# A change to a kernel

A Trainium2 kernel in raw Bass. Each change is traced through the code before it is run; then its result is given, and at the end why.

## The inputs

From the reference program:

~~~python
D_MODEL = 1024
BATCH = 1
SEQ = 256
DEPTH = 2
N_EVEN = (DEPTH + 1) // 2
N_ODD = DEPTH // 2
A_WIDTH = D_MODEL // 2
A_GROUP = 128
A_GROUPS = A_WIDTH // A_GROUP
A_CHUNK = 128
LN_EPS = 1e-5
B_WIDTH = D_MODEL // 2
B_HEAD = 64
B_HEADS = B_WIDTH // B_HEAD
LORA_W = 64
LORA_A = 64
LORA_G = 128
GN_EPS = 64e-5
SHIFT_W = 3 * B_WIDTH + LORA_W + LORA_A + LORA_G
EVEN_IN = 2 * A_WIDTH + SHIFT_W
C_HEAD = 64
C_HEADS = D_MODEL // C_HEAD
C_PATTERNS = ((128, 1), (512, 4), (2048, 16))
Q_BLOCK = 128
NEG_INF = -1e30
D_FF = 2816
CONV_WIDTH = 3
RMS_EPS = 1e-6
N_EVEN_2 = (DEPTH + 1) // 2
N_ODD_2 = DEPTH // 2
N_SUB = 3
FFN_RES = 0.5
D_FF_2 = ((8 * D_MODEL // 3 + 127) // 128) * 128
POOL_WINDOWS = (2, 4, 8, 16)
POOL_GROUPS = len(POOL_WINDOWS)
POOL_DIM = D_MODEL // 2
POOL_GROUP_DIM = POOL_DIM // POOL_GROUPS
D_SSM = D_MODEL
SSD_HEADDIM = 64
SSD_HEADS = D_SSM // SSD_HEADDIM
SSD_GROUPS = 2
D_STATE = 128
CONV_K = 4
CONV_DIM = D_SSM + 2 * SSD_GROUPS * D_STATE
def setup_inputs(seed=0):
    out = dict(first_inputs(seed))
    for name, value in second_inputs(seed + 1).items():
        if name != "x":
            out[name + "_2"] = value
    for name, value in third_inputs(seed + 2).items():
        if name != "x":
            out[name + "_3"] = value
    return out
def setup_inputs(seed=0):
    import zlib
    import numpy as np
    out = dict(_drawn_inputs(seed))
    spreads = {}
    factors = {'ev_ln_g': 5.213,
     'ev_ln_b': 4.75,
     'ev_b_s': 3.521,
     'ev_w2': 6.523,
     'ev_a0': 2.914,
     'ev_k_k': 8.0,
     'ev_k_a': 6.025,
     'ev_gn_g': 6.441,
     'ev_gn_b': 5.47,
     'od_norm': 8.0,
     'pool_scale_2': 5.388,
     'ssd_conv_b_2': 6.823,
     'ssd_d_2': 6.97,
     'ssd_norm_g_2': 3.486,
     'mla_q_norm_g_2': 8.0,
     'mla_kv_norm_g_2': 7.605,
     'gla_out_norm_3': 3.205,
     'conv_b_3': 4.033}
    for name, (base, spread) in spreads.items():
        noise = np.random.default_rng([zlib.crc32(name.encode()), seed]).standard_normal(out[name].shape)
        drawn = base * np.exp(spread * noise) if base else spread * noise
        out[name] = jnp.asarray(drawn.astype(out[name].dtype))
    for name, factor in factors.items():
        out[name] = (out[name] * factor).astype(out[name].dtype)
    return out
~~~

## The kernel

This version passes the check below. Parts that the changes do not touch are left out, as marked.

~~~python
from contextlib import ExitStack
import numpy as np
import concourse.bass as bass
from concourse import mybir
F32 = mybir.dt.float32
F32R = mybir.dt.float32r
I32 = mybir.dt.int32
ALU = mybir.AluOpType
ACT = mybir.ActivationFunctionType
P = 128
T = 256
NCH = T // P
D = 1024
KD = D // P
# ... lines 15 to 18 left out
SLOTS = 3
# ... lines 20 to 29 left out
BASE = {}
UNITS = 0
for _n, _k, _c in STREAM:
    BASE[_n] = UNITS
# ... lines 34 to 114 left out
def three_blocks(nc, dram, out, counts):
    S = Steps(counts)
    stack = ExitStack()
    with stack:
# ... lines 119 to 126 left out
        hf = sb("hf", [P, KD, T])
# ... lines 128 to 170 left out
        h_hi = sb("h_hi", [P, KD, T], F32R)
        h_lo = sb("h_lo", [P, KD, T], F32R)
# ... lines 173 to 185 left out
        def after(name):
            return steps[name.split(":")[0]], S.at(name)
        def step(name):
            S.mark(name)
            return steps[name.split(":")[0]], 1
# ... lines 191 to 208 left out
        ones, ident, blk64, tri = C("ones"), C("ident"), C("blk64"), C("tri", 256)
# ... lines 210 to 226 left out
        def lo(dve, n, i=0):
            if not isinstance(i, int) or n < UNITS:
                dve.wait_ge(hi_ready, n + 1 + i * 3)
                dve.tensor_tensor(w_lo[:, n % SLOTS], ring[:, n % SLOTS], w_hi[:, n % SLOTS],
                                  ALU.subtract).then_inc(lo_ready[n % SLOTS], 1)
# ... lines 232 to 241 left out
        def unit_by_kind(pe, n):
# ... lines 243 to 257 left out
            for k in range(KD):
                if n == 0 and k % 2 == 0:
                    pe.wait_ge(*after(f"dve:ev.lo{k // 2}"))
# ... lines 261 to 278 left out
        def a_unit(pe, n, bank, i=0, blocks=2, ks=KD, parts=None, mid=None):
            pe.wait_ge(lo_ready[n % SLOTS], n // SLOTS + 1 + i)
            s = n % SLOTS
            if parts:
# ... lines 283 to 289 left out
                for k in range(ks):
                    if k % 2 == 0:
                        pe.wait_ge(*after(f"dve:{parts}.lo{k // 2}"))
# ... lines 293 to 344 left out
        def norm_act_squares(act, tag, src, kb, eps, ready, dst=0):
            for q, (k, n) in enumerate(square_tiles(tag, kb)):
                for w in ready(q):
                    act.wait_ge(*w)
                act.activation(hf[:, dst + k:dst + k + n], src[:, k:k + n], ACT.Square).then_inc(*step(f"act:{tag}.sq{q}"))
# ... lines 350 to 383 left out
        def keep_warm(pe, n, bank=1, tag=None):
            for _ in range(n):
                if tag == "ev":
                    pe.matmul(ps[bank][:, 0:T], once[:, 0:P], once[:], start=True, stop=True)
                else:
                    pe.matmul(ps[bank][:, 0:T], ones, tri, start=True, stop=True)
# ... lines 390 to 442 left out
        def norm_pe_over(pe, tag):
            over = norm_banks(tag)[1]
            pe.wait_ge(*after(f"dve:{tag}.rstd"))
            for c in range(NCH):
                done = pe.matmul(ps[over][:, c * P:(c + 1) * P], rtok[:, c:c + 1].broadcast_to([P, P]), ident,
# ... lines 448 to 460 left out
        def twice_tables(dve):
            ones_at = twice_w[:].rearrange("p a k b -> p (a k) b")[:, :, 0]
            dve.tensor_copy(ones_at, ones[:, 0:2 * KD])
            for w, name in enumerate(TWICE.values()):
# ... lines 465 to 476 left out
        def norm_dve_parts(dve, tag, src, kb, gain, shift=None, dst=0, split=True, to=None):
            dve.wait_ge(*after(f"pe:{tag}.over"))
            rstd_over = ps[norm_banks(tag)[1]][:, 0:T]
            for k in range(kb):
                dve.scalar_tensor_tensor(out=hf[:, dst + k] if to is None else to[:, k], in0=src[:, k],
                                         scalar=gain(k), in1=rstd_over, op0=ALU.mult,
                                         op1=ALU.mult).then_inc(*step(f"dve:{tag}.h{k}"))
            for q in range(kb // 2 if split else 0):
                dve.wait_ge(*after(f"act:{tag}.hi{2 * q + 1}"))
                k = dst + 2 * q
                if shift is None:
                    done = dve.tensor_tensor(h_lo[:, k:k + 2], hf[:, k:k + 2], h_hi[:, k:k + 2], ALU.subtract)
                else:
                    for j in range(2):
                        done = dve.scalar_tensor_tensor(out=h_lo[:, k + j], in0=hf[:, k + j], scalar=shift(k + j),
                                                        in1=h_hi[:, k + j], op0=ALU.add, op1=ALU.subtract)
                done.then_inc(*step(f"dve:{tag}.lo{q}"))
        DOWN_BANKS = {"dil": (2, 3, 0, 1), "mla": (2, 3, 0, 1)}
        def residual_dve(dve, tag, last_unit, factor=None, between=None):
            if tag in TWICE:
                dve.wait_ge(*after(f"dve:{tag}.re7"))
            for q, (k, n) in enumerate(square_tiles(tag, KD)):
# ... lines 499 to 516 left out
        def b_stage_pe(pe, name, waits, tag, shift=0, begin=0):
            for l in range(begin, count[name]):
# ... lines 519 to 522 left out
                b_unit(pe, BASE[name] + l, 0, lambda kk: e_hi[:, 2 * l + kk - KD] if far else h_hi[:, (2 * l + kk + shift) % KD],
                       lambda kk: e_lo[:, 2 * l + kk - KD] if far else h_lo[:, (2 * l + kk + shift) % KD],
# ... lines 525 to 531 left out
        def b_stage_dve(dve, name, owed=0):
            for l in range(count[name] - owed):
                lo(dve, BASE[name] + l + SLOTS)
# ... lines 535 to 583 left out
        def a_stage_dve(dve, name, ch=None, behind={}):
            groups(dve, name, 0, ch or count[name], lambda n, i: lo(dve, n + SLOTS, i))
            for l in range(ch or count[name], count[name]):
                lo(dve, BASE[name] + l + SLOTS)
# ... lines 588 to 593 left out
        MOD_TURN = {name: [FFN_TURNS * q, FFN_TURNS * max(q - 2, 0)] for q, name in enumerate(MOD_FIRST)}
# ... lines 595 to 686 left out
        def ffn_dve(dve, name):
            f = int(name[3:])
            conv = name in conv_ffns
            def up(m, n, i):
# ... lines 691 to 706 left out
                if m % 2 == 0:
                    lo(dve, n + SLOTS, i)
# ... lines 709 to 715 left out
                if m % 2 == 1 and m < KF - 1:
                    lo(dve, n + SLOTS, i)
                if name in dve_alone:
                    dve.wait_ge(ghi_done, 22 * f + m + 1 + i * 2)
                    dst, src = (g_lo[:, m], g_hi[:, m]) if isinstance(i, int) else (g_lo[:, m + 2 * i], g_hi[:, m + 2 * i])
                    dve.tensor_tensor(dst, gf[:, e], src, ALU.subtract).then_inc(glo_done, 1)
# ... lines 722 to 728 left out
            def down(j, n, i):
                if name in dve_alone and j < 9:
                    lo(dve, n + SLOTS, i)
# ... lines 732 to 738 left out
        def ffn_pool(pool, name):
            f = int(name[3:])
            def up(m, n, i):
                pool.wait_ge(ghi_done, 22 * f + m + 1 + i * 2)
                dst, src = (g_lo[:, m], g_hi[:, m]) if isinstance(i, int) else (g_lo[:, m + 2 * i], g_hi[:, m + 2 * i])
                pool.tensor_tensor(dst, gf[:, m % 2], src, ALU.subtract).then_inc(glo_done, 1)
            def down(j, n, i):
                if j < 9:
                    lo(pool, n + SLOTS, i)
            ffn_order(pool, name, up, down)
        def ffn_pool_owed(pool, n):
            if n < UNITS:
                pool.wait_ge(lo_ready[(n - 1) % SLOTS], (n - 1) // SLOTS + 1)
                lo(pool, n)
        EB, EW = 5632, 9216
        ev_raw = carve(0, 22, T)
# ... lines 755 to 760 stand in the diff
        ev_vtok = carve(EW + 2048, NCH, 512)
        ev_ws = carve(EW + 3072, 4, P)
        ev_ya = carve(EW + 6656, 4, T)
        ev_w2a2 = carve(EW + 4608, 512)
# ... lines 765 to 772 left out
        ev_ar = carve(EW, 4, NCH, 2, P)
        ev_be = carve(EW + 2048, 4, NCH, P)
# ... lines 775 to 777 left out
        ev_bonus = carve(EW + 10752, 4, T)
        ev_m4 = [carve(EW + 6656, 8, 4, P), carve(5120, 8, 4, P)]
        ev_xq, ev_xo, ev_ltc = carve(1024, 16, 2, 64), carve(3072, 16, 64), carve(4096, 16, 64)
        ev_mt = [carve(EW + 6144, 4, 64), carve(EW + 11776, 4, 64)]
        ev_y = hf[:, 0:4].rearrange("p a b -> p (a b)").rearrange("p (m t) -> p m t", m=16)
        halves = [slice(0, 64), slice(64, P)]
# ... lines 784 to 793 left out
        ev_pair, ev_pairT, ev_ident = ev_lc[:, 0:64], ev_lc[:, 384:448], ev_lc[:, 448:512]
        ev_lev = ev_lc[:, 64:384].rearrange("p (l t) -> p l t", l=5)
        tri2 = tri.rearrange("p (e t) -> p e t", e=2)
        omka = sb("omka", [P, 4])
        omu = sb("omu", [P, 14])
        def bank(i, *shape):
            names = "abcde"[:len(shape)]
            return ps[i][:, 0:int(np.prod(shape))].rearrange(
                f"p ({' '.join(names)}) -> p {' '.join(names)}", **dict(zip(names[1:], shape[1:])))
        def by_block(ap, nb):
            return ap.unsqueeze(1).broadcast_to([P, nb, ap.shape[-1]])
        def by_token(ap, n):
            return ap.unsqueeze(len(ap.shape)).broadcast_to([*ap.shape, n])
        def ev_act_loads(act):
            s = load_sem("ev")
# ... lines 809 to 813 left out
            act.dma_start(gb_hot[0:33], dram["c_gla"][0:33, 0:384]).then_inc(load_sem("rel"), 16)
            act.dma_start(gb_rel[0:32], dram["rel_bias"]).then_inc(load_sem("rel"), 16)
            act.dma_start(gb_rel[32:33], dram["const"][0:1, CCOL["ones"]:CCOL["ones"] + 8]).then_inc(load_sem("rel"), 16)
            act.dma_start(ev_rows[0:1], dram["ev_rows"].rearrange("(a p) n -> a p n", a=1)).then_inc(s, 16)
# ... lines 818 to 828 stand in the diff
                                       ALU.mult).then_inc(*step(f"pool:ev.mt{n}"))
            for g in range(4):
                if g == 0:
                    pool.wait_ge(*after("pool:ev.mt19"))
                pool.wait_ge(*after(f"dve:ev.xx5_{g}"))
                copied = pool.tensor_copy(ev_xo[64:P, 4 * g:4 * g + 4], ev_xq[64:P, 4 * g:4 * g + 4, 1])
            copied.then_inc(*step("pool:ev.xo"))
        def ev_pe_early(pe):
            raw, pm = ev_raw, ev_pm
# ... lines 838 to 840 left out
            for l in range(2, EV_UNITS):
                if l == 3:
                    pe.wait_ge(z_free, zbase["ev_in"] + 2)
# ... lines 844 to 851 left out
                if l == 6:
                    pe.wait_ge(load_sem("ev"), 96)
                    pe.wait_ge(*after("act:ev.lora"))
                    pe.wait_ge(*after("dve:ev.xc"))
                    for c in range(NCH):
                        pe.matmul(ps[3 + c][:], pm[0:64, 12, c * P:(c + 1) * P], ev_w2a2[0:64], start=True, stop=False)
                        for b in (2 * c, 2 * c + 1):
                            done = pe.matmul(bank(5 + b // 2, 2, T)[:, b % 2], ev_w2a2[64:128, b * P:(b + 1) * P],
                                             pm[64:128, 12], start=True, stop=True)
# ... lines 861 to 875 left out
                if l == 10:
                    pe.wait_ge(*after("dve:ev.kkm"))
                    for b in range(4):
                        for c in range(NCH):
                            for e in range(2):
                                d = b * P + 64 * e
# ... lines 882 to 897 stand in the diff
            for b in range(4):
# ... lines 899 to 909 stand in the diff
                pe.matmul(ps[3 + c][:], ones[0:1], ev_rows[0:1, 1], start=True, stop=False, skip_group_check=True)
            for c in range(NCH):
                for g in range(4):
# ... lines 913 to 918 stand in the diff
            pe.wait_ge(*after("act:ev.g"))
            pe.wait_ge(*after("dve:ev.p11"))
            for c in range(NCH):
# ... lines 922 to 927 stand in the diff
                for b in range(4):
                    done = pe.transpose(bank((5, 2)[j], 4, P)[:, b], src[:, b, 0], ident)
# ... lines 930 to 959 stand in the diff
                    done = pe.matmul(ps[6][64 * e:64 * e + 64, 64 * h:64 * h + 64], ev_m4[0][:, h, 1, 64 * e:64 * e + 64],
                                     ev_v[:, 0, 64 * h:64 * h + 64], start=h == 0, stop=h == 7, skip_group_check=True)
            done.then_inc(*step("pe:ev.r0"))
            for h in range(0, 8, 2):
                for e in range(2):
                    pe.matmul(bank(7, 4, 64)[64 * e:64 * e + 64, h // 2], ev_m4[1][:, h, 1, 64 * e:64 * e + 64],
                              ev_v[:, 1, 64 * h:64 * h + 64], start=h == 0, stop=False, skip_group_check=True)
            pe.wait_ge(*after("act:ev.bk"))
            for l in range(6):
                for g in range(4):
# ... lines 970 to 975 left out
                    for q in range(4):
                        m, o = 4 * g + q, bank(n % 2, 8, 64)
                        if l == 5:
                            done = pe.matmul(o[64:P, q], ev_m4[g // 2][0:64, g % 2 + 2 * q, 3, 64:P], ev_xq[0:64, m, 0],
                                             start=True, stop=True)
                            continue
                        for e in halves:
                            done = pe.matmul(o[e, q], ev_mt[g % 2][e, q], ev_xq[e, m, 0], start=True, stop=True)
# ... lines 984 to 992 left out
            pe.wait_ge(*after("dve:ev.yalo"))
# ... lines 994 to 996 left out
            for h in range(1, 8, 2):
                for e in range(2):
                    pe.matmul(bank(6, 4, 64)[64 * e:64 * e + 64, h // 2], ev_m4[1][:, h, 1, 64 * e:64 * e + 64],
# ... lines 1000 to 1009 left out
            for h in range(8):
                r = ev_rows_of(h)
                done = pe.matmul(bank(7 - h % 2, 4, 64)[:, h // 2], ev_ar[r, h // 2, 1, 1], ev_z[r, h // 2], start=False,
# ... lines 1013 to 1020 left out
            for h in range(8):
                r = ev_rows_of(h)
                pe.matmul(bank(7, 4, P)[r, h // 2], ev_z[r, h // 2], ev_ar[r, h // 2, 1, 0], start=h < 2, stop=False,
# ... lines 1024 to 1030 left out
            for b in range(4):
                done = pe.matmul(bank(6 + b // 2, 2, T)[:, b % 2], blk64, ev_o[:, b], start=True, stop=True)
            done.then_inc(*step("pe:ev.om"))
            ev_out_part(pe, 1, 0, 7)
            pe.wait_ge(*after("act:ev.osq"))
            head_sums(pe, "ev.o", ps[0])
            ev_out_part(pe, 1, 7, 10)
# ... lines 1038 to 1043 stand in the diff
            for h in range(8):
                m, o = 8 * c + 4 * (h % 2) + h // 2, ps[c][:, 64 * h:64 * h + 64]
                pe.matmul(o[0:64], ev_xq[0:64, m, 1], ev_r[0:64, h], start=True, stop=True)
                done = pe.matmul(o[64:P], ev_xo[:, m], ev_r[:, h], start=True, stop=True)
            done.then_inc(*step(f"pe:ev.u{c}"))
        def ev_pe_values(pe, c, at, first):
            for h in range(8):
                pe.matmul(bank(at, 4, P)[ev_rows_of(h), h // 2], ev_v[:, c, 64 * h:64 * h + 64], ev_m4[c][:, h, 0],
                          start=first and h < 2, stop=False, skip_group_check=True)
        def ev_pe_corrections(pe, c, at):
            for h in range(8):
                done = pe.matmul(bank(at, 4, P)[ev_rows_of(h), h // 2], ev_u[:, h], ev_m4[c][:, h, 2], start=False, stop=h > 5,
                                 skip_group_check=True)
            done.then_inc(*step(f"pe:ev.o{c}"))
        def ev_out_part(pe, l, first, end):
# ... lines 1059 to 1062 left out
            for kk, b in [(i // 8, i % 8) for i in range(first, end)]:
                c = (8 * kk + b) * P
                done = product(pe, down_block(b, False), (w_hi[:, s, c:c + P], w_lo[:, s, c:c + P]), h_hi[:, 2 * l + kk],
                               h_lo[:, 2 * l + kk], l == 0 and kk == 0 and b % 2 == 0, False, skip_group_check=True)
            if end == 16:
                done.then_inc(unit_done, 1)
        def head_sums(pe, tag, sums):
            for b in range(4):
                done = token_sums(pe, sums, b, lambda c: slice(8 * c + 2 * b, 8 * c + 2 * b + 2), blk64[:, 0:P:64],
                                  NCH, True)
            done.then_inc(*step(f"pe:{tag}ss"))
        def head_over(pe, tag, first):
            pe.wait_ge(*after(f"dve:{tag}rs"))
            for c in range(NCH):
                for h in range(8):
                    done = pe.matmul(bank(first + h // 4, 2, T)[64 * (h % 2):64 * (h % 2) + 64, h // 2 % 2, c * P:(c + 1) * P],
                                     hroot[:, 1, 8 * c + h:8 * c + h + 1].broadcast_to([P, 64]), ident,
                                     start=True, stop=True)
            done.then_inc(*step(f"pe:{tag}over"))
# ... lines 1082 to 1090 stand in the diff
                    done = pe.matmul(o[0:64, q, 1], ev_y[64:P, m], ev_xq[64:P, m, 1], start=True, stop=True)
                    continue
                for e in halves:
                    pe.matmul(o[e, q, 0], ev_xq[e, m, 1], ev_y[e, m], start=True, stop=True)
                for e in halves:
                    done = pe.matmul(o[e, q, 1], ev_y[e, m], ev_xq[e, m, 1], start=True, stop=True)
            done.then_inc(*step(f"pe:ev.xx{l}_{g}"))
        def ev_act_early(act):
            raw, pm = ev_raw, ev_pm
            for l in range(EV_UNITS):
                n = BASE["ev_in"] + l
# ... lines 1102 to 1104 left out
                if 3 <= l < 10:
                    act.wait_ge(z_free, zbase["ev_in"] + l)
                    for b in ORDER[2 * l - 6:2 * l - 4]:
                        act.activation(pm[:, b], raw[:, raw_of[b]], ACT.Copy, scale=omu[:, b:b + 1]).then_inc(*step(f"act:ev.p{b}"))
                if l == 3:
                    act.wait_ge(*after("dve:ev.xc"))
                    act.activation(ev_sq, ev_xc, ACT.Square).then_inc(*step("act:ev.sq"))
                if l == 4:
                    act.wait_ge(*after("dve:ev.p13"))
                    act.activation(pm[0:64, 12], pm[0:64, 12], ACT.Tanh)
                    act.activation(pm[:, 13], pm[:, 13], ACT.Sigmoid).then_inc(*step("act:ev.lora"))
# ... lines 1116 to 1119 left out
                if l == 6:
                    act.wait_ge(*after("dve:ev.kk0"))
                    act.wait_ge(unit_done, BASE["ev_in"] + 1)
                    act.activation(hf[:, 0:4], ev_kk, ACT.Square).then_inc(*step("act:ev.kksq"))
# ... lines 1124 to 1131 left out
                if l == 8:
# ... lines 1133 to 1142 left out
                    done.then_inc(*step("act:ev.e2"))
                if l == 10:
                    act.wait_ge(*after("pe:ev.f"))
                    act.activation(ev_f, ps[7][:, 0:4], ACT.Exp, scale=-HALF_E).then_inc(*step("act:ev.f"))
                    act.wait_ge(*after("pe:ev.vT"))
# ... lines 1148 to 1150 left out
        def ev_act(act):
            raw, pm = ev_raw, ev_pm
# ... lines 1153 to 1159 left out
            act.dma_start(skew, gb_row[0:8].unsqueeze(1).broadcast_to([8, P, 384])).then_inc(load_sem("skew"), 16)
# ... lines 1161 to 1164 left out
            act.wait_ge(*after("dve:ev.ya"))
            act.activation(h_hi[:, 0:4], ev_ya, ACT.Copy).then_inc(*step("act:ev.yahi"))
            act.wait_ge(*after("pe:ev.bk"))
            for j in range(2):
                done = act.activation(ev_bk[:, j], ps[(5, 2)[j]][:], ACT.Copy)
# ... lines 1170 to 1176 stand in the diff
                    act.wait_ge(*after(f"pe:ev.y{n}"))
                    if l == 0 and g == 0:
                        act.wait_ge(*after("pe:ev.bonus"))
                        act.wait_ge(*after("dve:ev.kk"))
                    if l > 0:
                        act.wait_ge(*after(f"pe:ev.xx{l - 1}_{g}"))
                    r = slice(0 if l < 5 else 64, P)
# ... lines 1184 to 1186 left out
            act.activation(hf[:, 0:4], ev_oc, ACT.Square).then_inc(*step("act:ev.osq"))
# ... lines 1188 to 1190 left out
            for j in range(2):
                act.wait_ge(*after(f"dve:ev.yb{j}"))
                act.activation(h_hi[:, 4 + 2 * j:6 + 2 * j], ev_yb[:, 2 * j:2 * j + 2],
                               ACT.Copy).then_inc(*step(f"act:ev.ybhi{j}"))
# ... lines 1195 to 1201 stand in the diff
                                             op0=ALU.mult, op1=ALU.add).then_inc(*step("dve:ev.xc"))
                if 3 <= l < 10:
                    for b in ORDER[2 * l - 6:2 * l - 4]:
                        dve.wait_ge(*after(f"act:ev.p{b}"))
                        dve.scalar_tensor_tensor(out=pm[:, b, 1:T], in0=raw[:, raw_of[b], 0:T - 1], scalar=V("ev_mu", b),
                                                 in1=pm[:, b, 1:T], op0=ALU.mult, op1=ALU.add).then_inc(*step(f"dve:ev.p{b}"))
                if l == 5:
                    dve.wait_ge(*after("dve:ev.p7"))
                    for b in range(4):
                        done = dve.tensor_scalar(ev_kk[:, b], pm[:, 4 + b], V("ev_k_k", b), None, ALU.mult)
# ... lines 1212 to 1215 left out
                    dve.tensor_tensor(ev_xc, ev_xc, by_block(rstd[:], 4), ALU.mult).then_inc(*step("dve:ev.v1"))
                if l == 6:
                    dve.wait_ge(*after("dve:ev.v1"))
                    for b in range(4):
                        done = dve.tensor_scalar(ev_xc[:, b], ev_xc[:, b], V("ev_ln_g", b), V("ev_ln_b", b), ALU.mult, ALU.add)
                    done.then_inc(*step("dve:ev.vn"))
                if l == 7:
                    dve.wait_ge(*after("act:ev.a"))
                    for b in range(4):
                        done = dve.tensor_scalar(hf[:, 4 + b], ev_a[:, b], V("ev_k_a", b), omka[:, b:b + 1], ALU.mult, ALU.add)
                    done.then_inc(*step("dve:ev.ka1"))
                    dve.wait_ge(*after("dve:ev.ka1"))
                    dve.tensor_tensor(pm[:, 4:8], pm[:, 4:8], hf[:, 4:8], ALU.mult).then_inc(*step("dve:ev.k"))
                if l == 8:
# ... lines 1230 to 1233 left out
                    for b in range(4):
                        done = dve.scalar_tensor_tensor(out=hf[:, 4 + b], in0=pm[:, b], scalar=V("ev_r_k", b),
                                                        in1=pm[:, 4 + b], op0=ALU.mult, op1=ALU.mult)
                    done.then_inc(*step("dve:ev.rk"))
                    dve.wait_ge(*after("act:ev.kkr"))
                    dve.reciprocal(hroot[:, 1], hroot[:, 0]).then_inc(*step("dve:ev.krs"))
                if l == 10:
# ... lines 1241 to 1247 left out
                    dve.wait_ge(*after("pe:ev.vT"))
                    r4 = pm[:, 0:4].rearrange("p b (c t) -> p b c t", c=2)
                    dve.tensor_tensor(ev_ar[:, :, :, 0], r4, ev_e1[:, :, :, 0], ALU.mult)
                    dve.tensor_tensor(ev_ar[:, :, :, 1], ev_kk.rearrange("p b (c t) -> p b c t", c=2), ev_e1[:, :, :, 1],
                                      ALU.mult).then_inc(*step("dve:ev.ar"))
        def ev_dve_solved(dve, c):
            dve.wait_ge(*after(f"pe:ev.u{c}"))
            dve.tensor_scalar(ev_u.rearrange("p h v -> p (h v)"), ps[c][:], -1.0, None, ALU.mult).then_inc(*step(f"dve:ev.u{c}"))
        def ev_dve(dve):
# ... lines 1257 to 1311 stand in the diff
                if l == 3:
                    for b in range(4):
                        done = dve.tensor_scalar(ev_bonus[:, b], ev_bonus[:, b], V("ev_gn_b", b), None, ALU.add)
                    done.then_inc(*step("dve:ev.shift"))
# ... lines 1316 to 1335 left out
            for j in range(2):
                s = slice(2 * j, 2 * j + 2)
# ... lines 1338 to 1344 left out
                dve.tensor_tensor(ev_oc[:, s], ev_oc[:, s], ev_bonus[:, s], ALU.add).then_inc(*step(f"dve:ev.ob{j}"))
                dve.wait_ge(*after(f"dve:ev.ob{j}"))
                dve.tensor_tensor(ev_yb[:, s], ev_oc[:, s], ev_g[:, s], ALU.mult).then_inc(*step(f"dve:ev.yb{j}"))
            for j in range(2):
                dve.wait_ge(*after(f"act:ev.ybhi{j}"))
                dve.tensor_tensor(h_lo[:, 4 + 2 * j:6 + 2 * j], ev_yb[:, 2 * j:2 * j + 2], h_hi[:, 4 + 2 * j:6 + 2 * j],
                                  ALU.subtract).then_inc(*step(f"dve:ev.yblo{j}"))
# ... lines 1352 to 1408 left out
        def att_pe_step(pe, a, k):
            t, n = a["tag"], a["heads"] // 2
            if k < n:
# ... lines 1412 to 1416 left out
                for j in range(last + 1):
                    for c in range(NCH):
                        for e, h in enumerate(pair):
# ... lines 1420 to 1424 left out
            if m >= 0:
                pe.wait_ge(*after(f"act:{t}.pt{m}"))
                if m % 2 == 0 and m >= 4:
                    pe.wait_ge(*after(f"dve:{t}.lo{m // 2 - 2}"))
# ... lines 1429 to 1436 left out
            if 0 <= m < n:
# ... lines 1438 to 1440 left out
                for e in range(2):
                    for j in range(3):
                        done = pe.transpose(ps[4 + e][:, j * P:(j + 1) * P],
                                            a["s"][:, (2 * m + e) % 6, j * P:(j + 1) * P], ident)
# ... lines 1445 to 1475 left out
        def att_dve_step(dve, a, k, between=None):
# ... lines 1477 to 1493 left out
            if 0 <= m < n:
                pair = slice(2 * m, 2 * m + 2)
# ... lines 1496 to 1504 left out
            if m >= 0 and m % 2 == 1:
                j = m // 2
                dve.wait_ge(*after(f"act:{t}.hi{j}"))
                dve.tensor_tensor(a["to"][1][:, 2 * j:2 * j + 2], bank(6 + j % 2, 2, T), a["to"][0][:, 2 * j:2 * j + 2],
                                  ALU.subtract).then_inc(*step(f"dve:{t}.lo{j}"))
        def att_rows(a, h, c):
            return a["s"][:, h % 6, 0:P] if c == 0 else a["s"][:, h % 6, P:3 * P]
        def att_parts(a):
            return [f"dve:{a['tag']}.lo{j}" for j in range(a["heads"] // 4)]
# ... lines 1514 to 1531 left out
        def dil_pe(pe):
# ... lines 1533 to 1540 left out
            for l, (what, _) in enumerate(DIL_ORDER):
# ... lines 1542 to 1550 left out
            for l in range(4):
                if l < 3:
                    att(12 + l)
                pe.wait_ge(*after(f"dve:dil.att.lo{l}"))
# ... lines 1555 to 1558 left out
        def dil_act(act):
            b = BASE["qkv"]
            act.dma_start(dl_bias, dram["c_dil"]).then_inc(load_sem("dil"), 16)
            for l, (what, j) in enumerate(DIL_ORDER):
# ... lines 1563 to 1579 left out
        def dil_dve(dve):
            b = BASE["qkv"]
            for l in range(16):
                low = (lambda l=l: lo(dve, b + l + 2)) if 1 <= l <= 14 else None
# ... lines 1584 to 1615 left out
        def mla_pe(pe):
# ... lines 1617 to 1668 left out
            for l in range(4):
# ... lines 1670 to 1674 left out
                pe.wait_ge(*after(f"dve:mla.att.lo{l}"))
                b_unit(pe, BASE["mla_o"] + l, 0, lambda kk: n_hi[:, 2 * l + kk], lambda kk: n_lo[:, 2 * l + kk], l == 0, l == 3,
                       "mla" if l == 3 else None, banks=DOWN_BANKS["mla"], mid=(lambda: att(ML_HEAD[16])) if l == 2 else None)
        def mla_act(act):
# ... lines 1679 to 1681 left out
            def squares(tag, j, dst):
                act.wait_ge(z_free, z + (1 if tag == "mla.kv" else 2 + j))
                src = ml_kv_in if tag == "mla.kv" else ml_q_in[:, 2 * j:2 * j + 2]
                act.activation(hf[:, dst:dst + 2], src, ACT.Square).then_inc(*step(f"act:{tag}.sq{j}"))
            def halves():
                for k in range(2):
                    act.wait_ge(*after(f"dve:mla.kv.h{k}"))
                    act.activation(e_hi[:, k], hf[:, 6 + k], ACT.Copy).then_inc(*step(f"act:mla.kv.hi{k}"))
# ... lines 1690 to 1737 left out
        def mla_dve(dve):
# ... lines 1739 to 1748 left out
            dve.tensor_tensor(e_lo[:, 0:2], hf[:, 6:8], e_hi[:, 0:2], ALU.subtract).then_inc(*step("dve:mla.kv.lo0"))
# ... lines 1750 to 1757 left out
            dve.tensor_scalar(ml_turn, ml_turn, MAGIC, None, ALU.subtract).then_inc(*step("dve:mla.t1"))
# ... lines 1759 to 1818 left out
        def ssd_pool(pool):
# ... lines 1820 to 1834 left out
            pool.tensor_tensor(sd_pd, sd_pd, sd_u, ALU.subtract).then_inc(*step("pool:ssd.d"))
            for j in range(3):
                s = slice(2 * j, 2 * j + 2)
                pool.wait_ge(*after(f"dve:ssd.yz{j}"))
                pool.tensor_tensor(hf[:, s], sd_y[:, s], sd_y[:, s], ALU.mult).then_inc(*step(f"pool:ssd.gsq{j}"))
                if j == 1:
                    pool.wait_ge(*after("pool:ssd.gsq1"))
                    pool.tensor_tensor(hf[:, 0:2], hf[:, 0:2], hf[:, 2:4], ALU.add).then_inc(*step("pool:ssd.gs0"))
                if j == 2:
                    pool.wait_ge(*after("pool:ssd.gsq2"))
                    pool.tensor_tensor(hf[:, 4], hf[:, 4], hf[:, 5], ALU.add).then_inc(*step("pool:ssd.gs1"))
# ... lines 1846 to 1982 left out
        def ssd_act(act):
# ... lines 1984 to 2052 left out
            act.activation(hf[:, 6:8], sd_y[:, 6:8], ACT.Square).then_inc(*step("act:ssd.gsq3"))
# ... lines 2054 to 2063 left out
        def ssd_dve(dve):
# ... lines 2065 to 2151 left out
            def low(j):
# ... lines 2153 to 2155 left out
                dve.tensor_tensor(lo_, hf[:, 2 * j:2 * j + 2], hi_, ALU.subtract).then_inc(*step(f"dve:ssd.ylo{j}"))
# ... lines 2157 to 2188 left out
        def gla_pool(pool):
            for h in range(4):
                pool.wait_ge(*after(f"act:gla.gsq{h}"))
                pool.tensor_tensor(hf[:, 2 * h], hf[:, 2 * h], hf[:, 2 * h + 1], ALU.add).then_inc(*step(f"pool:gla.gpair{h}"))
        def gla_pe(pe):
# ... lines 2194 to 2276 left out
            for l in range(2):
                pe.wait_ge(*after(f"dve:gla.att.lo{1 - l}"))
# ... lines 2279 to 2281 left out
        def gla_act(act):
# ... lines 2283 to 2319 left out
            def squares():
                act.activation(root[:, 2:3], eps_at[1e-6], ACT.Sqrt)
                for h in range(4):
                    act.wait_ge(*after(f"pe:gla.o{h}"))
                    act.activation(hf[:, 2 * h:2 * h + 2], bank(2 + h, 2, T), ACT.Square).then_inc(*step(f"act:gla.gsq{h}"))
# ... lines 2325 to 2357 left out
        def gla_dve(dve):
# ... lines 2359 to 2399 left out
            def low():
                for h in range(4):
                    s = slice(2 * h, 2 * h + 2)
                    dve.wait_ge(*after(f"act:gla.ghi{h}"))
                    dve.tensor_tensor(p_lo[:, s], gl_r[:, s], p_hi[:, s], ALU.subtract).then_inc(*step(f"dve:gla.glo{h}"))
# ... lines 2405 to 2422 left out
            def last_low(q):
                s, p = slice(2 * q, 2 * q + 2), (2 * q + 4) % KD
                dve.wait_ge(*after(f"act:gla.mhi{q}"))
                dve.tensor_tensor(h_lo[:, p:p + 2], gl_mixed[:, s], h_hi[:, p:p + 2], ALU.subtract).then_inc(*step(f"dve:gla.mlo{q}"))
# ... lines 2427 to 2440 left out
        with nc.Block() as block:
            @block.sync
            def _(sp):
# ... lines 2444 to 2497 left out
                for q in range(4):
                    sp.wait_ge(*after(f"dve:{last}.h{2 * q + 1}"))
                    sp.dma_start(out[:, 2 * q * T:(2 * q + 2) * T],
                                 hf[:, 2 * q:2 * q + 2].rearrange("p k t -> p (k t)")).then_inc(stored, 16)
# ... lines 2502 to 2593 left out
def lay_out(a):
    at = {}
    def ev_in():
# ... lines 2597 to 2700 left out
~~~

## The check

Each version is built for the chip and then run in the instruction-level simulator with its race detector on. The run must end, and the outputs must be finite and agree with the reference within bounds. A version can fail by a data race, a semaphore race, a deadlock, NaN or inf, wrong values, a read of memory that it has not written, or a refusal by the build. The simulator fills memory that was never written with NaN and refuses most reads of bytes that still belong to an earlier tile.

## Change 1, to the kernel above

~~~diff
--- before.py
+++ after.py
@@ -755,6 +755,8 @@
         ORDER = (12, 13, 4, 5, 6, 7, 0, 1, 2, 3, 8, 9, 10, 11)
         raw_of = {b: 4 + j for j, b in enumerate(ORDER)}
         EV_UNITS = 11
+        EV_HEADS = list(range(8, 16)) + list(range(8))
+        EV_BANKS, EV_LOWER = (6, 7, 3, 2), (0, 1, 4, 5)
         ev_pm = carve(EB, 14, T)
         ev_xc = carve(EW, 4, T)
         ev_sq = carve(EW + 1024, 4, T)
@@ -818,11 +820,20 @@
         def ev_pool(pool):
             pool.wait_ge(load_sem("ev"), 96)
             pool.tensor_tensor(ev_ws, ev_ws, by_block(tri[:, 0:P], 4), ALU.mult).then_inc(*step("pool:ev.ws"))
+            def first_step(g):
+                pool.wait_ge(*after(f"act:ev.lt{g}"))
+                xt = ev_xq[:, 4 * g:4 * g + 4, 1]
+                pool.tensor_tensor(xt, ev_ltc[:, 4 * g:4 * g + 4], by_block(ev_pairT, 4), ALU.mult).then_inc(*step(f"pool:ev.xm{g}"))
+                pool.wait_ge(*after(f"pool:ev.xm{g}"))
+                pool.tensor_tensor(xt, by_block(ev_ident, 4), xt, ALU.subtract).then_inc(*step(f"pool:ev.xt{g}"))
             for l in range(5):
                 for g in range(4):
                     n = 4 * l + g
-                    if l == 0:
-                        pool.wait_ge(*after(f"act:ev.lt{g}"))
+                    if n < 2:
+                        first_step(g)
+                    if n == 2:
+                        first_step(2)
+                        first_step(3)
                     if n >= 2:
                         pool.wait_ge(*after(f"pe:ev.y{n - 2}"))
                     pool.tensor_tensor(ev_mt[g % 2], ev_ltc[:, 4 * g:4 * g + 4], by_block(ev_lev[:, l], 4),
@@ -882,16 +893,16 @@
                                 done = pe.matmul(ps[7][64 * e:64 * e + 64, b:b + 1], ev_sg[:, c, d:d + 64],
                                                  blk64[:, 64 - 64 * c:65 - 64 * c], start=c == 0, stop=c == 1)
                     done.then_inc(*step("pe:ev.f"))
-                    pe.wait_ge(*after("act:ev.e2"))
-                    head_over(pe, "ev.k", 5)
-                    pe.wait_ge(*after("dve:ev.vn"))
-                    for c in range(NCH):
-                        for k in range(4):
-                            done = pe.transpose(bank(3 + c, 4, P)[:, k], ev_xc[:, k, c * P:(c + 1) * P], ident)
-                    done.then_inc(*step("pe:ev.vT"))
                 if l >= 3:
                     pe.wait_ge(z_free, zbase["ev_in"] + l - 2)
                 a_unit(pe, BASE["ev_in"] + l, l % 3, 0)
+            pe.wait_ge(*after("act:ev.e2"))
+            head_over(pe, "ev.k", 5)
+            pe.wait_ge(*after("dve:ev.vn"))
+            for c in range(NCH):
+                for k in range(4):
+                    done = pe.transpose(bank(3 + c, 4, P)[:, k], ev_xc[:, k, c * P:(c + 1) * P], ident)
+            done.then_inc(*step("pe:ev.vT"))
         def ev_pe(pe):
             raw, pm = ev_raw, ev_pm
             pe.wait_ge(z_free, zbase["ev_in"] + EV_UNITS)
@@ -899,11 +910,6 @@
                 done = pe.matmul(bank(b // 2, 2, T)[:, b % 2], ev_g2[:, b * P:(b + 1) * P], pm[:, 13],
                                  start=True, stop=True)
             done.then_inc(*step("pe:ev.g"))
-            pe.wait_ge(*after("dve:ev.rk"))
-            pe.wait_ge(*after("act:ev.f"))
-            for b in range(4):
-                done = pe.matmul(bank(2 if b < 2 else 7, 2, T)[:, b % 2], blk64, hf[:, 4 + b], start=True, stop=True)
-            done.then_inc(*step("pe:ev.bonus"))
             pe.wait_ge(*after("act:ev.vtok"))
             pe.wait_ge(*after("pool:ev.ws"))
             for c in range(NCH):
@@ -913,6 +919,11 @@
                     done = pe.matmul(bank(3 + c, 4, P)[:, g], ev_vtok[:, c, g * P:(g + 1) * P], ev_ws[:, g], start=False,
                                      stop=g == 3, skip_group_check=True)
             done.then_inc(*step("pe:ev.mixed"))
+            pe.wait_ge(*after("dve:ev.rk"))
+            pe.wait_ge(*after("act:ev.f"))
+            for b in range(4):
+                done = pe.matmul(bank(2 if b < 2 else 7, 2, T)[:, b % 2], blk64, hf[:, 4 + b], start=True, stop=True)
+            done.then_inc(*step("pe:ev.bonus"))
             pe.wait_ge(*after("dve:ev.kk"))
             pe.wait_ge(load_sem("rel"), 48)
             pe.matmul(ps[6][0:8, 0:384], gb_rel[0:33], gb_hot[0:33], start=True, stop=True).then_inc(*step("pe:gla.bias"))
@@ -922,6 +933,7 @@
                 for b in range(4):
                     done = pe.transpose(bank(c, 4, P)[:, b], pm[:, 8 + b, c * P:(c + 1) * P], ident)
             done.then_inc(*step("pe:ev.v"))
+            keep_warm(pe, 3, 5)
             pe.wait_ge(*after("dve:ev.ka"))
             pe.wait_ge(*after("dve:ev.bonus"))
             for j, src in enumerate((ev_be, ev_ka)):
@@ -930,30 +942,22 @@
             done.then_inc(*step("pe:ev.bk"))
             pe.wait_ge(*after("dve:ev.kk"))
             pe.wait_ge(*after("act:gla.biasrow"))
-            for m in range(16):
+            for i, m in enumerate(EV_HEADS):
                 c, h = m // 8, m % 8
-                r = slice(64 * (h % 2), 64 * (h % 2) + 64)
-                if m >= 2:
-                    pe.wait_ge(*after(f"dve:ev.m4_{m - 2}"))
-                o = bank(6 + m % 2, 4, P)
+                r = halves[h % 2]
+                if i == 2:
+                    pe.wait_ge(*after("dve:ev.ya"))
+                if i == 3:
+                    pe.wait_ge(*after("act:ev.bk"))
+                if i >= 4:
+                    pe.wait_ge(*after(f"dve:ev.m4_{i - 4}"))
+                o = bank(EV_BANKS[i % 4], 4, P)
                 ar = ev_ar[r, h // 2, c]
                 pe.matmul(o[:, 0:2], ev_ka[r, h // 2, c], ar, start=True, stop=True)
                 done = pe.matmul(o[:, 2:4], ev_be[r, h // 2, c], ar, start=True, stop=True)
-                done.then_inc(*step(f"pe:ev.m4_{m}"))
-            pe.wait_ge(*after("act:ev.v"))
-            pe.wait_ge(*after("act:ev.bk"))
-            pe.wait_ge(*after("dve:ev.ya"))
-            for g in range(4):
-                if g >= 2:
-                    pe.wait_ge(*after(f"act:ev.lt{g - 2}"))
-                for q in range(4):
-                    c, h = g // 2, 2 * q + g % 2
-                    r = halves[h % 2]
-                    for e in halves:
-                        ar, be = ev_ar[r, h // 2, c, 1, e], ev_be[r, h // 2, c, e]
-                        pe.matmul(bank(g, 8, 64)[e, q], ar, be, start=True, stop=True)
-                        done = pe.matmul(bank(4 + g % 2, 8, 64)[e, q], be, ar, start=True, stop=True)
-                done.then_inc(*step(f"pe:ev.l{g}"))
+                done.then_inc(*step(f"pe:ev.m4_{i}"))
+                if i % 3 == 0 and 3 <= i <= 12:
+                    ev_pe_lower(pe, i // 3 - 1)
             pe.wait_ge(*after("dve:ev.m4_15"))
             for h in range(8):
                 for e in range(2):
@@ -1038,6 +1042,17 @@
             pe.wait_ge(*after("dve:ev.oc"))
             head_over(pe, "ev.o", 6)
             ev_out_part(pe, 1, 10, 16)
+        def ev_pe_lower(pe, g):
+            if g == 0:
+                pe.wait_ge(*after("act:ev.v"))
+            for q in range(4):
+                c, h = g // 2, 2 * q + g % 2
+                r = halves[h % 2]
+                for e in halves:
+                    ar, be = ev_ar[r, h // 2, c, 1, e], ev_be[r, h // 2, c, e]
+                    pe.matmul(bank(EV_LOWER[g], 8, 64)[e, q], ar, be, start=True, stop=True)
+                    done = pe.matmul(bank(EV_LOWER[g], 8, 64)[e, 4 + q], be, ar, start=True, stop=True)
+            done.then_inc(*step(f"pe:ev.l{g}"))
         def ev_rows_of(h):
             return slice(64 * (h % 2), 64 * (h % 2) + 64)
         def ev_pe_solve(pe, c):
@@ -1082,9 +1097,9 @@
         def ev_pe_update(pe, l, g):
             pe.wait_ge(*after(f"act:ev.y{4 * l + g}"))
             n = 4 * l + g
-            if n < 2:
-                pe.wait_ge(*after(f"act:ev.lt{n + 2}"))
-            o = bank((4, 5, 2, 3)[g], 4, 2, 64)
+            if l == 0:
+                pe.wait_ge(*after(f"pool:ev.xt{g}"))
+            o = bank(2 + g, 4, 2, 64)
             for q in range(4):
                 m = 4 * g + q
                 if l == 5:
@@ -1170,7 +1185,7 @@
             done.then_inc(*step("act:ev.bk"))
             for g in range(4):
                 act.wait_ge(*after(f"pe:ev.l{g}"))
-                act.activation(ev_ltc[:, 4 * g:4 * g + 4], bank(4 + g % 2, 8, 64)[:, 0:4], ACT.Copy).then_inc(*step(f"act:ev.lt{g}"))
+                act.activation(ev_ltc[:, 4 * g:4 * g + 4], bank(EV_LOWER[g], 8, 64)[:, 4:8], ACT.Copy).then_inc(*step(f"act:ev.lt{g}"))
             for l in range(6):
                 for g in range(4):
                     n = 4 * l + g
@@ -1195,7 +1210,8 @@
         def ev_dve_early(dve):
             raw, pm = ev_raw, ev_pm
             for l in range(EV_UNITS):
-                lo(dve, BASE["ev_in"] + l + SLOTS)
+                if l < 9:
+                    lo(dve, BASE["ev_in"] + l + SLOTS)
                 if l == 2:
                     dve.wait_ge(*after("pe:ev.mean"))
                     dve.scalar_tensor_tensor(out=ev_xc, in0=by_block(ps[6][:, 0:T], 4), scalar=-1.0 / 512, in1=raw[:, 0:4],
@@ -1257,55 +1273,53 @@
             raw, pm = ev_raw, ev_pm
             dve.wait_ge(z_free, zbase["ev_in"] + EV_UNITS)
             dve.wait_ge(*after("dve:ev.ar"))
-            dve.wait_ge(*after("pe:ev.bonus"))
-            for j in range(2):
-                done = dve.tensor_tensor(ev_bonus[:, 2 * j:2 * j + 2], bank((2, 7)[j], 2, T), pm[:, 8 + 2 * j:10 + 2 * j],
-                                         ALU.mult)
-            done.then_inc(*step("dve:ev.bonus"))
             dve.wait_ge(*after("pe:ev.mixed"))
             dve.wait_ge(*after("dve:ev.b"))
             dve.wait_ge(*after("act:ev.e2"))
             dve.tensor_tensor(ev_be, ev_a.rearrange("p b (c t) -> p b c t", c=2), ev_e2, ALU.mult)
             k4 = pm[:, 4:8].rearrange("p b (c t) -> p b c t", c=2)
             dve.tensor_tensor(ev_ka, k4, ev_e2, ALU.mult).then_inc(*step("dve:ev.ka"))
+            dve.wait_ge(*after("pe:ev.bonus"))
+            for j in range(2):
+                done = dve.tensor_tensor(ev_bonus[:, 2 * j:2 * j + 2], bank((2, 7)[j], 2, T), pm[:, 8 + 2 * j:10 + 2 * j],
+                                         ALU.mult)
+            done.then_inc(*step("dve:ev.bonus"))
             for c in range(NCH):
                 t = slice(c * P, (c + 1) * P)
                 done = dve.tensor_tensor(ev_ya[:, :, t], bank(3 + c, 4, P), raw[:, 18:22, t], ALU.mult)
             done.then_inc(*step("dve:ev.ya"))
-            dve.wait_ge(*after("act:ev.yahi"))
-            dve.tensor_tensor(h_lo[:, 0:4], ev_ya, h_hi[:, 0:4], ALU.subtract).then_inc(*step("dve:ev.yalo"))
-            for m in range(16):
-                dve.wait_ge(*after(f"pe:ev.m4_{m}"))
-                if m == 0:
+            for i, m in enumerate(EV_HEADS):
+                if i == 8:
+                    dve.wait_ge(*after("act:ev.yahi"))
+                    dve.tensor_tensor(h_lo[:, 0:4], ev_ya, h_hi[:, 0:4], ALU.subtract).then_inc(*step("dve:ev.yalo"))
                     dve.wait_ge(*after("dve:ev.yalo"))
-                if m == 8:
+                dve.wait_ge(*after(f"pe:ev.m4_{i}"))
+                if i == 0:
                     dve.wait_ge(*after("pe:ev.v"))
                     dve.wait_ge(*after("dve:ev.bonus"))
-                dve.tensor_tensor(ev_m4[m // 8][:, m % 8].rearrange("p (f e) t -> p f e t", f=2),
-                                  bank(6 + m % 2, 2, 2, P), tri2.unsqueeze(1).broadcast_to([P, 2, 2, P]), ALU.mult).then_inc(*step(f"dve:ev.m4_{m}"))
+                    dve.wait_ge(*after("dve:ev.ya"))
+                dve.tensor_tensor(ev_m4[m // 8][:, m % 8].rearrange("p (f e) t -> p f e t", f=2), bank(EV_BANKS[i % 4], 2, 2, P),
+                                  tri2.unsqueeze(1).broadcast_to([P, 2, 2, P]), ALU.mult).then_inc(*step(f"dve:ev.m4_{i}"))
             for g in range(4):
-                dve.wait_ge(*after(f"pe:ev.l{g}"))
-                xg = ev_xq[:, 4 * g:4 * g + 4]
                 dve.wait_ge(*after(f"act:ev.lt{g}"))
+                x = ev_xq[:, 4 * g:4 * g + 4, 0]
                 if g == 0:
                     dve.wait_ge(*after("act:ev.f"))
-                dve.tensor_tensor(xg[:, :, 0], bank(g, 8, 64)[:, 0:4], by_block(ev_pair, 4), ALU.mult)
-                dve.tensor_tensor(xg[:, :, 1], ev_ltc[:, 4 * g:4 * g + 4], by_block(ev_pairT, 4),
-                                  ALU.mult).then_inc(*step(f"dve:ev.x{g}"))
+                dve.tensor_tensor(x, bank(EV_LOWER[g], 8, 64)[:, 0:4], by_block(ev_pair, 4), ALU.mult).then_inc(*step(f"dve:ev.x{g}"))
                 dve.wait_ge(*after(f"dve:ev.x{g}"))
-                for e in range(2):
-                    done = dve.tensor_tensor(xg[:, :, e], by_block(ev_ident, 4), xg[:, :, e], ALU.subtract)
-                done.then_inc(*step(f"dve:ev.xx0_{g}"))
+                dve.tensor_tensor(x, by_block(ev_ident, 4), x, ALU.subtract).then_inc(*step(f"dve:ev.xx0_{g}"))
             for l in range(6):
                 for g in range(4):
                     dve.wait_ge(*after(f"pe:ev.xx{l}_{g}"))
-                    o = bank((4, 5, 2, 3)[g], 4, 2, 64)
+                    o = bank(2 + g, 4, 2, 64)
                     if l == 5:
                         done = dve.tensor_scalar(ev_xo[0:64, 4 * g:4 * g + 4], o[0:64, :, 1], -1.0, None, ALU.mult)
                     else:
                         v = ev_xq[:, 4 * g:4 * g + 4]
                         done = dve.tensor_tensor(v, v, o, ALU.subtract)
                     done.then_inc(*step(f"dve:ev.xx{l + 1}_{g}"))
+                if l < 2:
+                    lo(dve, BASE["ev_in"] + 9 + l + SLOTS)
                 if l == 2:
                     dve.wait_ge(*after("pe:ev.r0"))
                     dve.tensor_copy(ev_r.rearrange("p h v -> p (h v)"), ps[6][:]).then_inc(*step("dve:ev.r0"))
~~~

### Trace

1. The hunks, in order.
- `EV_HEADS` runs heads 8..15 and then 0..7. `EV_BANKS` is (6,7,3,2) and `EV_LOWER` is (0,1,4,5).
- Pool: `first_step(g)` writes `ev_xq[...,1]`, with steps `xm`, `xt`.
- PE early: `ev.k` over (banks 5, 6) and `vT` (banks 3, 4) move behind unit 10.
- PE: `bonus` moves behind `mixed`; `keep_warm(pe, 3, 5)` is new; the m4 loop uses four banks with `ev_pe_lower` inside it.
- Update banks become `2 + g` with a wait on `xt`.
- ACT reads columns 4:8 of `EV_LOWER[g]`.
- DVE: the `lo` of l=9, 10 moves into the solve; `bonus` follows `ka`; m4 is reordered; x handles index 0 only.

2. PE early. Does moving `vT` behind `a_unit(10)` close a cycle? Unit 10 needs `z_free` at zbase+8 and the low part of BASE+10, which DVE issues at l=7. Neither needs l=10 work. ACT and DVE at l=10 wait for `pe:ev.vT`, which still comes on the same queue after unit 10. The banks differ: unit 10 uses bank 10%3 = 1, the moved work 3 to 6. No cycle appears; part of the l=10 lines is left out.

3. The deferred low parts. l=8 issues BASE+11; the solve issues BASE+12 after l=0 and BASE+13 after l=1. Order per slot is unchanged: 11, 12, 13. `ev_out_part(pe, 1, ...)` as printed comes after the solve's `pe:ev.om`, so its low part is issued long before. `lo` waits for `hi_ready` n+1, produced by the earlier stage. The `w_lo` slot of BASE+12 is that of unit 9, already used. This closes as far as the printed lines show.

4. `bonus` behind `mixed`. `mixed` writes banks 3, 4 after `act:ev.vtok`. `bonus` writes banks 2 and 7 after `act:ev.f`, which read bank 7; unit 8's bank 2 is covered by `z_free` zbase+11. DVE waits for `mixed`, writes be and ka, then waits for `bonus`; PE waits for neither ka nor bonus before issuing both producers. No cycle. `ev_be` (EW+2048..3072) covers `ev_vtok`, and its wait on `mixed` is kept.

5. `keep_warm` writes bank 5, columns 0:256. Could a reader of bank 5 be open? The over result there is consumed by `dve:ev.kk`, which PE waited for before `gla.bias`. The following `bk` transpose into bank 5 is on PE too, and the Trainium skill states that matmuls start and complete in program order. Closed.

6. The m4 banks by hand.
- i=0, bank 6: `gla.biasrow` has read it; waited.
- i=1, bank 7: `dve:ev.bonus` was waited before bk.
- i=2, bank 3: mixed, read by `dve:ev.ya`; waited at `i == 2`.
- i=3, bank 2: bk, read by ACT; `act:ev.bk` waited.
- i=4 waits m4_0 for bank 6; i=15 waits m4_11 for bank 2.

7. Lower products. `i % 3 == 0 and 3 <= i <= 12` gives i=3,6,9,12, hence g=0..3. Banks 0, 1 held ev.v; `act:ev.v` is waited at g=0. Bank 4 was read by ya, bank 5 by `act:ev.bk`, both waited. Two sets share one bank: columns 0:4 and 4:8 of [8, 64], 512 fp32 exactly. Each matmul has start and stop, so nothing accumulates; the skill's PSUM page says first_mm clears bits and not data, so the earlier columns survive. One g keeps one row tile, since h % 2 = g % 2. Do ACT and DVE collide in the bank? DVE waits `act:ev.lt{g}` before reading columns 0:4. No.

8. Memory under the reordered m4. `ev_m4[1]` is 5120..9216, covering raw blocks 20, 21 and all of `ev_pm` (5632..9216). It is now written first. Who still reads there? pm 8:12 are read by PE `ev.v` and DVE `bonus`; pm 13 by `ev.g`, ahead on PE; pm 4:8 by ka, ahead of bonus on DVE; raw 20, 21 by ya. At `i == 0` DVE waits `pe:ev.v`, `dve:ev.bonus`, `dve:ev.ya`. `ev_m4[0]` starts at EW+6656, as does `ev_ya`; its first write is i=8, after `yahi` and the wait on `yalo`. Every printed reader is covered.

9. Earlier ltc, xq and mt writes. ltc is 4096..5120 (raw 16..19). lt0 follows `pe:ev.l0`, after PE waited ya at i=2. xq, 1024..3072, is raw 4..11, dead by then. `ev_mt` at EW+6144 and EW+11776 is now written while m4 still reads `ev_ka`; where `ev_ka` is carved is left out, so no overlap can be claimed. Printed tenants (w2a2 to EW+5120, ya from EW+6656, bonus to EW+11776) do not meet mt.

10. Pool. n=0: first_step(0), mt0; n=1: first_step(1), mt1; n=2: first_step(2) and (3), then the wait on `pe:ev.y0`. lt3 needs l3 at i=12, which needs m4_8, which needs yahi; ACT issues yahi before bk and lt. None of these needs Pool past `pool:ev.ws`, which Pool issues before `first_step`, so there is no deadlock. `xt` waits `xm`, and all operands are SBUF, legal on GpSimd. `ev_pairT` and `ev_ident` lie in `ev_lc`, as does `ev_lev`, which Pool reads after its load wait.

11. Solve. DVE writes xq index 0, Pool index 1: disjoint 64-element runs. PE update at l=0 reads index 1 and waits `pool:ev.xt{g}`. DVE's first whole-v subtraction follows `pe:ev.xx0_g`, so it inherits that wait. Update banks: 2 and 3 were last read by m4_15 and m4_14 (PE waited m4_15); 4 and 5 by DVE x2, x3. Update n=2 follows `act:ev.y2`, whose product reads `ev_xq[...,0]`; its wait on `xx0` is in left-out lines, but the read needs it. y0 into bank 0 rests on the same.

12. Algebra: ev_ltc is still the be·ar product (now columns 4:8), x the ar·be one; ident minus the masked product is formed for both. c and h indices follow `m`, steps follow `i`, in both engines. Nothing fails. The riskiest new access is the early write of `ev_m4[1]` over pm and raw, closed by the three waits at `i == 0`. The forecast is a pass, with the left-out carve of `ev_ka` as the remaining doubt.

Verdict before the run: it passes the check (chance of passing: 82 in 100).

### Result

The version passed the check.

## Why change 1 passed

A near version failed with a data race:

~~~text
PsumBankConflict: PSUM bank conflict (core 0): DVE READ(ps0) and the earlier Activation READ(ps0) both use PSUM bank 0, partitions 0-31, and nothing orders them: the earlier instruction is Activation instruction #97 and engine DVE is only synchronized with Activation instructions through #96.
Prior Instruction I-12624 : ACT Activation wait:S[pe_steps]>=22 out=[dt.float32@mix_set+4096:[[21504, 128], [1, 256]]] in=[dt.float32@ps0_set+256:[[512, 128], [1, 256]], 0, 1, 0] func=ActivationFunctionType.Copy  update:S[act_steps]++1
[cut]
~~~

From that version to this one:

~~~diff
--- before.py
+++ after.py
@@ -1302,5 +1302,5 @@
                                   tri2.unsqueeze(1).broadcast_to([P, 2, 2, P]), ALU.mult).then_inc(*step(f"dve:ev.m4_{i}"))
             for g in range(4):
-                dve.wait_ge(*after(f"pe:ev.l{g}"))
+                dve.wait_ge(*after(f"act:ev.lt{g}"))
                 x = ev_xq[:, 4 * g:4 * g + 4, 0]
                 if g == 0:
~~~

The version holds where two engines now read one PSUM bank. `ev_pe_lower` puts both products of a group into `bank(EV_LOWER[g], 8, 64)`, columns 0:4 and 4:8. ACT copies columns 4:8 into `ev_ltc`; DVE reads columns 0:4 into `ev_xq`. Before the change DVE read `bank(g, 8, 64)` and ACT read `bank(4 + g % 2, 8, 64)`. These are different banks for each g, so for the bank read alone `pe:ev.l{g}` was enough; DVE also waited for `act:ev.lt{g}` there, because it read `ev_ltc` itself.

With one shared bank, `dve.wait_ge(*after(f"act:ev.lt{g}"))` orders the DVE read behind the ACT read. It covers `pe:ev.l{g}` too, because ACT waits for that step first.

The near version kept DVE on `pe:ev.l{g}`. Its message shows the ACT copy reading `ps0_set+256`, 256 columns, which is columns 4:8 of bank 0, so the pair is group 0. DVE was synchronized only through ACT instruction #96, and the copy is #97. The columns are disjoint, yet the pair conflicts: the message and the Trainium skill's PSUM page agree that the unit is bank and 32-partition quadrant, reads against reads included.

On a chip. No chip run of this version is shown, and a pass in the simulator leaves that open.

The trace in hindsight. The forecast was right. Step 7 decided it: it asked whether ACT and DVE meet in the shared bank and named the `act:ev.lt{g}` wait. Step 12 ranked the early write of `ev_m4[1]` as the riskiest access, while the near run shows that the shared bank was the place that broke; that write's three waits at `i == 0` do stand in the code.

Step 9 left the place of `ev_ka` open, step 2 part of the l=10 lines, and step 11 the wait of the `y` products on `xx0`. The pass settles these for the simulated run only.

To carry over. When a change packs two results into one PSUM bank for two engines to read, check that one reader waits for the other and not only for the matmul; disjoint columns in the same quadrants still conflict.
